# A change to a kernel

A Trainium2 kernel in raw Bass. Each change is traced through the code before it is run; then its result is given, and at the end why.

## The inputs

From the reference program:

~~~python
D_MODEL = 2048
BATCH = 1
SEQ = 256
DEPTH = 1
N_Q_HEADS = 16
N_KV_HEADS = 4
HEAD_DIM = 64
WINDOW = 128
ATTN_BLOCK = 128
N_BUCKETS = 32
MAX_DISTANCE = 128
GLA_HEADS = 4
GLA_DK = D_MODEL // 2 // GLA_HEADS
GLA_DV = D_MODEL // GLA_HEADS
GLA_LOWRANK = 16
GLA_NORMALIZER = 16.0
GLA_CHUNK = 64
D_FF = 5632
CONV_WIDTH = 3
EPS = 1e-6
NEG_INF = -1e30
ATTN_Q_W = N_Q_HEADS * HEAD_DIM
ATTN_KV_W = N_KV_HEADS * HEAD_DIM
GLA_K_W = GLA_HEADS * GLA_DK
GLA_V_W = GLA_HEADS * GLA_DV
IN_SPLITS = (ATTN_Q_W, ATTN_KV_W, ATTN_KV_W, GLA_K_W, GLA_K_W, GLA_V_W, GLA_V_W, GLA_LOWRANK, D_MODEL, D_MODEL)
D_IN = sum(IN_SPLITS)
kernel_name = "hybrid_swa_sink_gla_convffn_adaln"
_drawn_inputs = setup_inputs
def setup_inputs(seed: int = 0) -> dict:
    key = jax.random.key(seed)
    ks = jax.random.split(key, 24)
    f32 = jnp.float32
    L, D = DEPTH, D_MODEL
    def nrm(k, shape, scale):
        return jax.random.normal(k, shape, f32) * scale
    return {
        "x": nrm(ks[0], (BATCH, SEQ, D), 1.0),
        "c": nrm(ks[1], (BATCH, D), 1.0),
        "rel_bias_table": nrm(ks[2], (N_BUCKETS, N_Q_HEADS), 0.5),
        "w_ada": nrm(ks[3], (L, D, 6 * D), D ** -0.5),
        "b_ada": nrm(ks[4], (L, 6 * D), 0.02),
        "norm1_gain": 1.0 + nrm(ks[5], (L, D), 0.02),
        "w_in": nrm(ks[6], (L, D, D_IN), D ** -0.5),
        "q_norm_gain": 1.0 + nrm(ks[7], (L, HEAD_DIM), 0.02),
        "k_norm_gain": 1.0 + nrm(ks[8], (L, HEAD_DIM), 0.02),
        "attn_sinks": nrm(ks[9], (L, N_Q_HEADS), 0.5),
        "w_gk_up": nrm(ks[10], (L, GLA_LOWRANK, GLA_K_W), GLA_LOWRANK ** -0.5),
        "b_gk": nrm(ks[11], (L, GLA_K_W), 0.02),
        "gla_norm_gain": 1.0 + nrm(ks[12], (L, GLA_DV), 0.02),
        "w_branch_attn": nrm(ks[13], (L, ATTN_Q_W, D), ATTN_Q_W ** -0.5),
        "w_branch_gla": nrm(ks[14], (L, GLA_V_W, D), GLA_V_W ** -0.5),
        "w_out": nrm(ks[15], (L, D, D), D ** -0.5),
        "norm2_gain": 1.0 + nrm(ks[16], (L, D), 0.02),
        "w_ffn_up": nrm(ks[17], (L, D, 2 * D_FF), D ** -0.5),
        "ffn_conv_w": nrm(ks[18], (L, CONV_WIDTH, 2 * D_FF), CONV_WIDTH ** -0.5),
        "ffn_conv_b": nrm(ks[19], (L, 2 * D_FF), 0.02),
        "w_ffn_down": nrm(ks[20], (L, D_FF, D), D_FF ** -0.5),
    }
def setup_inputs(seed=0):
    import zlib
    import numpy as np
    out = dict(_drawn_inputs(seed))
    spreads = {}
    factors = {'norm1_gain': 5.208,
     'q_norm_gain': 8.0,
     'k_norm_gain': 8.0,
     'attn_sinks': 200.0,
     'b_gk': 8.0,
     'gla_norm_gain': 8.0,
     'norm2_gain': 14.109,
     'ffn_conv_b': 16.573,
     'rel_bias_table': 5.2}
    for name, (base, spread) in spreads.items():
        noise = np.random.default_rng([zlib.crc32(name.encode()), seed]).standard_normal(out[name].shape)
        drawn = base * np.exp(spread * noise) if base else spread * noise
        out[name] = __import__('jax').numpy.asarray(drawn.astype(out[name].dtype))
    for name, factor in factors.items():
        out[name] = (out[name] * factor).astype(out[name].dtype)
    return out
~~~

## The kernel

This version passes the check below. Parts that the changes do not touch are left out, as marked.

~~~python
from contextlib import ExitStack
import numpy as np
import concourse.bass as bass
from concourse import mybir
F32 = mybir.dt.float32
F32R = mybir.dt.float32r
ALU = mybir.AluOpType
ACT = mybir.ActivationFunctionType
AX = mybir.AxisListType
ds = bass.ds
P = 128
D = 2048
T = 256
KT = D // P
NB = 512
NT = NB // P
HQ, HKV, DH = 16, 4, 64
NBUCKETS, MAXDIST = 32, 128
GH, DK, DV, LR, CH = 4, 256, 512, 16, 64
FF = 5632
FT = FF // P
# ... lines 22 to 24 left out
C_AQ, C_AKV, C_GQ, C_GV, C_GR, C_GLR = 0, 1024, 1536, 3584, 5632, 7680
C_GA, C_GB = 7696, 9744
# ... lines 27 to 29 left out
ADA_W = 1024
ADA_COLS = ADA_W // P
U_GA3 = 24
U_QKV = 32
# ... lines 34 to 36 left out
U_MERGE = 152
MERGE_UNITS = 8 + 4 + 8
U_WOUT = U_MERGE + 4 * MERGE_UNITS
U_UP = U_WOUT + 32
UP_STEPS = FF // NB
# ... lines 42 to 49 stand in the diff
GATE2_FIRST = 12
def one_hot_distances():
# ... lines 52 to 58 left out
def gate2_tile(d):
    if GATE2_FIRST <= d < GATE2_FIRST + KT:
# ... lines 61 to 66 stand in the diff
    def at(self, k=0):
        return self.base + k if self.i is None else self.i * self.per + (self.base + k)
    def slot(self, k):
# ... lines 70 to 75 left out
        self.eng, self.sem, self.n, self.i, self.per = eng, sem, 0, None, 0
# ... lines 77 to 88 left out
def layer(nc, x, c, rel, w_ada, b_ada, g1, w_in, qg, kg, sinks, wgk, bgk, ggla, wba, wbg, wo, g2,
# ... lines 90 to 100 left out
    x_t = x[0].rearrange("(t p) n -> p t n", p=P)
# ... lines 102 to 104 left out
    def sb(name, at, shape, dt=F32):
        return nc.alloc_sbuf_tensor_at(name, shape, dt, offset=base + int(at * KB))
    h_hi = sb("h_hi", 0, [P, KT, T], F32R)
    h_lo = sb("h_lo", 16, [P, KT, T], F32R)
    x1 = sb("x1", 0, [P, 2, D])
    h2 = sb("h2", 16, [P, KT, 2, T], F32R)
    early = sb("early", 32, [P, EARLY, 2, NB])
    gv = sb("gv", 32, [P, GH, 2, DV])
    yg_lo = sb("yg_lo", 32, [P, KT, T], F32R)
    bias = sb("bias", 48, [P, HQ, 2 * P])
    yg_hi = sb("yg_hi", 48, [P, KT, T], F32R)
    xnT = sb("xnT", 64, [P, KT, T])
# ... lines 117 to 130 left out
    rel_rows = sb("rel_rows", 130, [HQ, P])
    hr = sb("hr", 107, [P, NT, T])
# ... lines 133 to 138 left out
    p0 = sb("p0", 122, [P, NT, P])
    pt = sb("pt", 124, [P, 3, NB])
# ... lines 141 to 147 stand in the diff
    m_lo = sb("m_lo", 104, [P, KT, T], F32R)
    eg = sb("eg", 104, [P, 2, T])
# ... lines 150 to 177 left out
    colacc = sb("colacc", 200, [P, 2, NB])
# ... lines 179 to 185 left out
    ident = sb("ident", 204, [P, P])
    ones = sb("ones", 204.5, [P, P])
# ... lines 188 to 190 left out
    a1, a2 = small("a1", 2, 88, [P, KT]), small("a2", 2, 104, [P, KT])
    cact, snk = small("cact", 3, 88, [P, KT]), small("snk", 3, 104, [P, HQ])
# ... lines 193 to 195 left out
    mod = small("mod", 4, 120, [P, 96])
# ... lines 197 to 203 left out
    psum = nc.alloc_psum_tensor("ps", [P, 8, NB], F32)
    ps = psum[:, 0:4].rearrange("p (b c) (j t) -> p b (c j) t", b=2, t=T)
    b4 = psum[:, 4]
    b56 = psum[:, 5:7].rearrange("p c (j t) -> p (c j) t", t=T)
    b7 = psum[:, 7]
# ... lines 209 to 220 left out
    with ExitStack() as ctx:
        def sem(name):
            return ctx.enter_context(nc.semaphore(name))
# ... lines 224 to 227 left out
        used = sem("used")
# ... lines 229 to 238 left out
        early_full = [sem(f"early_full{i}") for i in range(EARLY)]
        col_done, col_sum, col_taken = sem("col_done"), sem("col_sum"), sem("col_taken")
        xahi_done, xa_ready = sem("xahi_done"), sem("xa_ready")
        ga_out, ga_saved, ga_in = sem("ga_out"), sem("ga_saved"), sem("ga_in")
        diag_ready, ga_row, ga_added, siga_done = sem("diag_ready"), sem("ga_row"), sem("ga_added"), sem("siga_done")
        cact_ready = sem("cact_ready")
        rel_ps, rel_sb, rel_out, bias_in, bias_ready = (
            sem("rel_ps"), sem("rel_sb"), sem("rel_out"), sem("bias_in"), sem("bias_ready"))
        snk_ps, snk_ready = sem("snk_ps"), sem("snk_ready")
        wgl_hi_done, wgl_ready = sem("wgl_hi_done"), sem("wgl_ready")
        hr_done, hhi_done, h_ready = sem("hr_done"), sem("hhi_done"), sem("h_ready")
        qk_sq, qk_sum, qk_rstd, k_ready, k_swapped = (
            sem("qk_sq"), sem("qk_sum"), sem("qk_rstd"), sem("k_ready"), sem("k_swapped"))
# ... lines 252 to 259 stand in the diff
        at_zero = sem("at_zero")
        o_ps, osq_done, osq_sum, oss_ps, rsg_ready = sem("o_ps"), sem("osq_done"), sem("osq_sum"), sem("oss_ps"), sem("rsg_ready")
# ... lines 262 to 268 stand in the diff
            sem("lo_half"), sem("cv0"), sem("cv_done"), sem("sil_done"), sem("gf_done"), sem("ghi_done"), sem("g_ready"))
        down_half, outs_ready, stored = sem("down_half"), sem("outs_ready"), sem("stored")
# ... lines 271 to 273 left out
        def _(sp):
            def load(u, k, src):
                if u.base + k >= SLOTS:
                    sp.wait_ge(lo_done, u.at(k - SLOTS + 1))
                sp.dma_start(stage[:, u.slot(k)], src).then_inc(stage_full[u.slot(k)], 16)
            def load_rows(a, k, src, kt, col, to=ada):
                if a.base + k >= ADA_SLOTS:
                    sp.wait_ge(ada_done, a.at(k - ADA_SLOTS + 1))
                col = slice(col, col + ADA_W)
                rows = src[:, kt, col] if isinstance(kt, int) else src[:, ds(kt, 1), col].rearrange("p k n -> p (k n)")
                sp.dma_start(to[:, a.slot(k)], rows).then_inc(ada_full[a.slot(k)], 16)
            def load_mod(e, k, to=ada):
                load_rows(Run(KT * e), k, ada_k, k, MOD_TILE[e] * P, to)
            def load_early(n):
# ... lines 288 to 294 stand in the diff
                    k, col = n // 3, C_GA + n % 3 * NB
# ... lines 296 to 302 stand in the diff
                sp.dma_start(ga_dram[b], ga_sb[:, b]).then_inc(ga_saved, 16)
            def store(b, t):
# ... lines 305 to 313 left out
            for t in range(2):
                sp.dma_start(x_tok[:, t], x_t[:, t]).then_inc(x_in[t], 16)
            for n in range(8):
# ... lines 317 to 337 stand in the diff
                    sp.dma_start(vrows[104:112, 1, :], rows(bgk[0], P)).then_inc(vec_in, 16)
                    sp.dma_start(vrows[112:116, 1, :], rows(ggla[0], P)).then_inc(vec_in, 16)
                    for half in range(2):
                        cols = slice(half * DH, (half + 1) * DH)
                        sp.dma_start(vrows[116:117, 1, cols], qg).then_inc(vec_in, 16)
                        sp.dma_start(vrows[117:118, 1, cols], kg).then_inc(vec_in, 16)
# ... lines 344 to 346 left out
                    sp.dma_start(hot[:], onehot).then_inc(misc_in, 16)
# ... lines 348 to 394 stand in the diff
            def two_by_two(unit0, views, col0, e, src, src_col):
                with sp.Fori(0, 2) as i:
                    for b in range(2):
                        u = Run(unit0 + 8 * b, i, 16)
                        a = Run(KT * e + 4 * b, i, 8)
# ... lines 400 to 406 left out
            for i in range(4):
# ... lines 408 to 426 left out
                if i == 0:
                    sp.wait_ge(yg_ready, 4)
                    gate_bias(gate1[:], 2 * KT).then_inc(gate1_in, 16)
            kt = 0
            for b in range(4):
# ... lines 432 to 440 stand in the diff
            with sp.Fori(0, UP_STEPS) as i:
# ... lines 442 to 445 left out
            for b in range(4):
                for k in range(DOWN_UNITS):
                    load(Run(U_DOWN + b * DOWN_UNITS), k, dn_u[k][:, :, b * NB:(b + 1) * NB])
                    n = gate2_tile(b * DOWN_UNITS + k)
                    if n == 0:
                        sp.wait_ge(used, U_DOWN)
                        gate_bias(gate2[:], 5 * KT).then_inc(gate2_in, 16)
# ... lines 453 to 506 left out
        def _(act):
            own = Own(act, act_own)
            def hi(u, k):
                act.wait_ge(stage_full[u.slot(k)], u.landed(k))
                if u.base + k >= SLOTS:
                    act.wait_ge(used, u.at(k - SLOTS + 1))
                act.activation(w_hi[:, u.slot(k)], stage[:, u.slot(k)], ACT.Copy).then_inc(hi_done, 1)
# ... lines 514 to 517 left out
            act.activation(cact[:], V_C, ACT.Silu).then_inc(cact_ready, 1)
# ... lines 519 to 525 left out
            act.activation(x_tok[:, 1], x_tok[:, 1], ACT.Copy, scale=rs1[:, 1:2]).then_inc(xs_act, 1)
            for n, (dst, src) in enumerate(((xnT[:, 0:4], ps[:, 0]), (xnT[:, 4:8], ps[:, 1]), (xnT[:, 8:12], b56),
                                            (xnT[:, 12:14], b4.rearrange("p (a t) -> p a t", a=2)),
                                            (xnT[:, 14:16], b7.rearrange("p (a t) -> p a t", a=2)))):
                act.wait_ge(x_tr, n + 1)
# ... lines 531 to 547 stand in the diff
                    act.wait_ge(x_tr, 5)
                act.activation(ga_sb[:, b], out2, ACT.Copy).then_inc(ga_out, 1)
# ... lines 550 to 554 left out
            for q in range(1, 4):
                for k in range(6 * q - 3, 6 * q + 3):
# ... lines 557 to 565 stand in the diff
            hi(u, 27)
            ga_away(2, ps_tok[:, 1], 24)
            hi(u, 28)
# ... lines 569 to 596 stand in the diff
                    hi(u, k)
                tiles = 2 if b == 0 else 4
                act.wait_ge(used, done)
# ... lines 600 to 603 left out
                sums = ps[:, 0] if b else b7.rearrange("p (j t) -> p j t", j=2)
# ... lines 605 to 615 left out
            def decays(h):
                act.activation(eg[:], lg[:, 2 * h:2 * h + 2], ACT.Exp, scale=1 / 16).then_inc(gla_exp, 1)
                act.activation(en[:], lg[:, 2 * h:2 * h + 2], ACT.Exp, scale=-1 / 16).then_inc(gla_exp, 1)
            def cross_decays(h):
                act.wait_ge(gla_arg, h + 1)
                act.activation(kx[:], kx[:], ACT.Exp, scale=1 / 16).then_inc(gla_exp, 1)
# ... lines 622 to 743 left out
            with act.Fori(0, UP_STEPS) as i:
                for b, cv in enumerate((cva, cvb)):
# ... lines 746 to 748 left out
                    for k in range(8):
                        hi(u, 8 + AHEAD + k)
                        if k == 0:
                            act.wait_ge(ps_free[1 - b], i + (16 + b))
                            for j in range(NT):
                                col = i * NT + (b * FT + j)
                                act.activation(cv[:, j], up[:, j], ACT.Identity,
                                               scale=vec[:, 4, ds(col, 1)], bias=vec[:, 1, ds(col, 1)]).then_inc(cv0, 1)
# ... lines 757 to 768 left out
        def _(dve):
            own = Own(dve, dve_own)
            TT, TS, STT = dve.tensor_tensor, dve.tensor_scalar, dve.scalar_tensor_tensor
            def lo(u, k):
                dve.wait_ge(hi_done, u.at(k + 1))
                TT(w_lo[:, u.slot(k)], stage[:, u.slot(k)], w_hi[:, u.slot(k)].bitcast(F32), ALU.subtract).then_inc(lo_done, 1)
            def times_c(a, k, kt, to=acc, first=False, tiles=ada, by=cact):
# ... lines 776 to 781 left out
                else:
                    STT(out=to[:], in0=tiles[:, a.slot(k)], scalar=cc, in1=to[:], op0=ALU.mult, op1=ALU.add).then_inc(ada_done, 1)
            def clear_acc():
                own(dve.memset(acc[:], 0.0))
            def take_mod(e):
                dve.wait_ge(mod_red, e + 1)
                m = slice(MOD_TILE[e], MOD_TILE[e] + ADA_COLS)
                TT(mod[:, m], modp, V_BADA[:, m], ALU.add).then_inc(mod_ready, 1)
# ... lines 790 to 792 left out
            def take_gate(e, dst, half, banks):
# ... lines 794 to 796 left out
                TT(dst[:, hi_cols], banks[1], dst[:, hi_cols], ALU.add).then_inc(mod_ready, 1)
            dve.wait_ge(vec_tr, 1)
            dve.tensor_copy(vec[:, 0], b7[:, 0:P]).then_inc(vec_ready, 1)
            dve.wait_ge(vec_ready, 1)
            own(STT(out=b1[:], in0=V_BADA[:, KT:2 * KT], scalar=1.0, in1=V_G1, op0=ALU.add, op1=ALU.mult))
            dve.wait_ge(cact_ready, 1)
            u = Run(0)
            def columns(n):
                quarter, part = n // 8, n % 8
                dve.wait_ge(early_full[part], 16 * (quarter + 1))
                for r in range(2):
# ... lines 808 to 814 stand in the diff
                        STT(out=to, in0=early[:, part, r], scalar=cact[:, kt:kt + 1], in1=to, op0=ALU.mult, op1=ALU.add).then_inc(col_done, 1)
            def take_scale(q):
                tiles = slice(4 * q, 4 * q + 4)
                dve.wait_ge(col_sum, q + 1)
                own(TT(a1[:, tiles], b4[:, 0:4], V_G1[:, tiles], ALU.mult))
                TT(a1[:, tiles], a1[:, tiles], b1[:, tiles], ALU.add).then_inc(col_taken, 1)
            def take_shift(q):
# ... lines 822 to 852 stand in the diff
            lo(u, 0)
# ... lines 854 to 937 stand in the diff
                    lo(u, k)
                dve.wait_ge(qk_rstd, b + 1)
                if b == 0:
                    STT(out=kT[:], in0=ps[:, 0, 0:2], scalar=V_KG, in1=rstd[:, 0:2], op0=ALU.mult, op1=ALU.mult).then_inc(k_ready, 1)
                    dve.tensor_copy(vt[:], ps[:, 0, 2:4]).then_inc(ps_free[0], 1)
                else:
# ... lines 944 to 950 stand in the diff
                    u = Run(U_GQK + 8 * b, i, 16)
                    a = Run(4 * b, i, 8)
                    for k in range(AHEAD, 8 + AHEAD):
                        lo(u, k)
                        if k < 8:
# ... lines 956 to 963 stand in the diff
                last = cum[:, :, :, CH - 1:CH]
                q3 = qx[:].rearrange("p t (c j) -> p t c j", j=CH)
                own(TT(kx[:].rearrange("p t (c j) -> p t c j", j=CH), last[:, :, 0:3].broadcast_to([P, 2, 3, CH]),
                       cum[:, :, 0:3], ALU.subtract))
                own(TT(q3[:, :, 0:3:2], cum[:, :, 2:4], last[:, :, 1:3].broadcast_to([P, 2, 2, CH]), ALU.add))
                TT(q3[:, :, 1:2], q3[:, :, 2:3], last[:, :, 1:2].broadcast_to([P, 2, 1, CH]), ALU.add).then_inc(gla_arg, 1)
            def decayed(h):
# ... lines 971 to 977 left out
                STT(out=qx[:, :, 2 * CH:3 * CH], in0=qv[:, :, 3 * CH:T], scalar=DK ** -0.5, in1=qx[:, :, 2 * CH:3 * CH], op0=ALU.mult, op1=ALU.mult).then_inc(gla_ready, 1)
            def attended_lo(g):
                dve.wait_ge(yahi_done, g + 1)
                TT(ya_lo[:, 2 * g:2 * g + 2].rearrange("p t (n q) -> p t n q", n=2),
                   b7.rearrange("p (n t q) -> p t n q", n=2, t=2),
                   ya_hi[:, 2 * g:2 * g + 2].rearrange("p t (n q) -> p t n q", n=2).bitcast(F32), ALU.subtract).then_inc(ya_ready, 1)
# ... lines 984 to 1068 left out
            for i in range(4):
# ... lines 1070 to 1100 left out
                TT(mrg2[:], ps_tok[:, (1 + n) % 2], sig_b[:], ALU.mult).then_inc(ps_free[(1 + n) % 2], 1)
                dve.wait_ge(ps_free[n % 2], merged_free(n + 1))
                dve.wait_ge(ps_free[(1 + n) % 2], merged_free(n + 2))
                TT(mrg[:], mrg[:], mrg2[:], ALU.add).then_inc(mrg_ready, 1)
# ... lines 1105 to 1112 left out
            for b in range(4):
                par = (1 + b) % 2
                cols = slice(b * NB, (b + 1) * NB)
                u = Run(U_WOUT + 8 * b)
                for k in range(AHEAD, 7 + AHEAD):
# ... lines 1118 to 1122 left out
                        merged_lo(3)
                    if b == 3 and k == AHEAD + 5:
# ... lines 1125 to 1131 stand in the diff
                dve.wait_ge(ps_free[par], 14 + (b + 1) // 2)
                TT(x1[:, :, cols], gated[:], x1[:, :, cols], ALU.add).then_inc(x1_done, 1)
                dve.wait_ge(x1_done, b + 1)
                lo(u, 7 + AHEAD)
            dve.wait_ge(x1sq_done, 8)
            dve.tensor_reduce(rs2[:], ssq[:], AX.X, ALU.add).then_inc(n2_sum, 1)
# ... lines 1138 to 1142 left out
            def h2_f(pair):
                if pair >= 2:
                    dve.wait_ge(h2_ready, pair - 1)
                dve.wait_ge(xn2_tr, pair // 2 + 1)
# ... lines 1147 to 1150 left out
            def h2_lo_of(pair):
                dve.wait_ge(h2f, pair + 1)
                dve.wait_ge(h2hi_done, pair + 1)
# ... lines 1154 to 1196 left out
            def block_out(b):
                cols = slice(b * NB, (b + 1) * NB)
# ... lines 1199 to 1224 left out
        def _(pe):
            def mm(out, lhsT, rhs, start, stop=False):
                return pe.matmul(out, lhsT, rhs, start=start, stop=stop, skip_group_check=True)
            def up_unit(u, k, b):
                pe.wait_ge(lo_done, u.at(k + 1))
                s = u.slot(k)
                for q in range(2):
                    kt = 2 * k + q
                    for j in range(NT):
                        cols = slice(j * P, (j + 1) * P)
# ... lines 1235 to 1238 left out
            def token_unit(u, k, out2, xh, xl, last, half_done=None):
# ... lines 1240 to 1244 left out
                for q, t in order:
                    kt = 2 * k + q
                    tok = slice(t * P, (t + 1) * P)
# ... lines 1248 to 1253 left out
            def unit(u, k, par, xh, xl, last, kind="feature"):
                pe.wait_ge(lo_done, u.at(k + 1))
                s = u.slot(k)
                for q in range(2):
                    kt = 2 * k + q
                    end = last and q == 1
                    if kind in ("feature", "keys+values"):
                        for j in range(NT if kind == "feature" else 2):
                            cols = slice(j * P, (j + 1) * P)
# ... lines 1263 to 1266 left out
                    if kind == "keys+values":
                        for t in range(2):
                            o = ps[:, par, 2 + t]
                            tok = slice(t * P, (t + 1) * P)
# ... lines 1271 to 1273 left out
                    if kind == "token":
                        for t in range(2):
                            o = ps_tok[:, par, t]
                            tok = slice(t * P, (t + 1) * P)
                            mm(o, xh[:, kt, tok], w_hi[:, s, q], kt == 0)
                            mm(o, xl[:, kt, tok], w_hi[:, s, q], False)
                            f = mm(o, xh[:, kt, tok], w_lo[:, s, q], False, end)
                f.then_inc(used, 1)
            def free(par, n):
                pe.wait_ge(ps_free[par], n)
            def reduce_mod(e):
                pe.wait_ge(ada_done, (e + 1) * KT)
                if e:
                    pe.wait_ge(mod_ready, e)
                for j in range(ADA_COLS):
# ... lines 1289 to 1299 stand in the diff
                pe.wait_ge(mod_ready, e)
                mm(banks[0], ones[:], sums[:, 0:NB], True, True)
                mm(banks[1], ones[:], sums[:, NB:2 * NB], True, True).then_inc(mod_red, 1)
            pe.wait_ge(consts, 1)
            pe.wait_ge(c_in, 16 * 3)
            pe.transpose(b7[:, 0:P], vrows[:, 0, :], ident[:]).then_inc(vec_tr, 1)
# ... lines 1306 to 1324 left out
            def head_sums(b):
                pe.wait_ge(qk_sq, b + 1)
                if b:
                    free(0, 1)
                if b == 2:
                    pe.wait_ge(qk_rstd, 2)
                for j in range(0, NT if b else 2, 2):
                    dst = ps[:, 0, j:j + 2] if b else b7.rearrange("p (j t) -> p j t", j=2)
                    f = mm(dst, halves[:], sq[:, j:j + 2], True, True)
                f.then_inc(qk_sum, 1)
            def first_unit(n):
                if n < U_GA3:
                    k, b = n // 3, n % 3
                    token_unit(Run(n - k), k, (b56_tok, ps_tok[:, 0], ps_tok[:, 1])[b], h_hi, h_lo, k == 7)
# ... lines 1339 to 1347 stand in the diff
                    pe.wait_ge(xa_ready, n // 3 + 1)
                first_unit(n)
                if n in (4, 10, 16):
                    reduce_early(n // 6 + 1)
                if n == 22:
                    reduce_early(4)
            pe.wait_ge(ga_out, 1)
            for n in range(U_GA3, U_QKV):
                first_unit(n)
                if n == 26:
# ... lines 1358 to 1393 stand in the diff
                for b in range(2):
                    u = Run(U_GQK + 8 * b, i, 16)
# ... lines 1396 to 1404 stand in the diff
                    rows = slice(DH * half, DH * (half + 1))
                    q = qT[rows, 2 * g + t // 2]
                    kk = (kT if g % 2 == half else kS)[rows, g // 2]
                    mm(b56[:, 2 * half + t // 2], q[:, P:2 * P], kk, True, True)
                    o = b7[:, (t // 2) * P:(t // 2 + 1) * P] if half == 0 else b4[:, T + (t // 2) * P:T + (t // 2 + 1) * P]
                    f = mm(o, q[:, 0:P], kk[:, 0:P], True, True)
# ... lines 1411 to 1459 left out
            with pe.Fori(0, 2) as i:
                for b in range(2):
# ... lines 1462 to 1482 left out
                    for j in range(NT):
                        cols = slice(j * P, (j + 1) * P)
# ... lines 1485 to 1535 left out
            for g in range(4):
# ... lines 1537 to 1539 left out
                for j in range(NT):
                    for t in range(2):
                        cols = slice((NT * g + j) * P, (NT * g + j + 1) * P)
# ... lines 1543 to 1584 left out
~~~

## The check

Each version is built for the chip and then run in the instruction-level simulator with its race detector on. The run must end, and the outputs must be finite and agree with the reference within bounds. A version can fail by a data race, a semaphore race, a deadlock, NaN or inf, wrong values, a read of memory that it has not written, or a refusal by the build. The simulator fills memory that was never written with NaN and refuses most reads of bytes that still belong to an earlier tile. The race detector takes semaphore waits and drains, with what follows from them, as order. Queue order serves between TensorE's matmuls and transposes, except in the row-tile case below; on another engine it does not order a compute instruction's write after an earlier compute instruction's read, whatever the distance. It also counts as data races, when nothing orders them, two engines on one PSUM bank and 32-partition quadrant, reads included; two matmuls from different row tiles of one tiling mode into one bank and quadrant; and two Pool instructions in which different Q7 cores both read or both write the same 16 partitions, the cores being counted from each operand's start partition. A wait on an engine's compute instruction covers its earlier compute instructions. Most reads of SBUF or PSUM bytes last written under another tensor's name are refused, padding included.

## Change 1, to the kernel above

~~~diff
--- before.py
+++ after.py
@@ -42,8 +42,9 @@
 U_DOWN = U_UP + 16 * UP_STEPS
 DOWN_UNITS = FT // 2
 UNITS = U_DOWN + 4 * DOWN_UNITS
-QK_STEPS = ((56, 58, 54), (58, 59, 55), (59, 60, 56))
+QK_STEPS = ((55, 56, 52), (56, 58, 54), (58, 60, 56))
 EARLY = 8
+ON_DVE = 2 * (EARLY - 1)
 E_GATE1, E_GATE2 = 4, 8
 MOD_TILE = (None, None, 48, 56, 32, 40, 64, 72, 80, 88)
 WOUT_EXTRA = ((1, 2, 1, 2), (1, 1, 1, 2), (1, 1, 1, 2), ())
@@ -61,6 +62,8 @@
         return d - GATE2_FIRST
     if GATE2_FIRST + KT < d <= GATE2_FIRST + 2 * KT:
         return d - GATE2_FIRST - 1
+def second_unit_of(n):
+    return (n // 3, n % 3) if n < 18 else (6 + n % 2, (n - 18) // 2)
 class Run:
     def __init__(self, base, i=None, per=0):
         self.base, self.i, self.per = base, i, per
@@ -141,7 +144,6 @@
     wgl = sb("wgl", 126, [P, KT, LR])
     wgl_hi = sb("wgl_hi", 127, [P, KT, LR], F32R)
     wgl_lo = sb("wgl_lo", 128, [P, KT, LR], F32R)
-    glr = sb("glr", 129, [P, 2, LR])
     glrT = sb("glrT", 129.25, [LR, T])
     lnp = sb("lnp", 130, [P, 2, T])
     wgk_s = sb("wgk_s", 132, [LR, 8 * P])
@@ -252,8 +254,7 @@
         scored, m_ready, exped, p_ready = sem("scored"), sem("m_ready"), sem("exped"), sem("p_ready")
         p_tr, pt_ready, pv_done, yahi_done, ya_ready = (
             sem("p_tr"), sem("pt_ready"), sem("pv_done"), sem("yahi_done"), sem("ya_ready"))
-        glr_ps, glr_sb, glrT_ps, glrT_sb, z_ps, z_sb = (
-            sem("glr_ps"), sem("glr_sb"), sem("glrT_ps"), sem("glrT_sb"), sem("z_ps"), sem("z_sb"))
+        glr_ps, glrT_sb, z_ps, z_sb = sem("glr_ps"), sem("glrT_sb"), sem("z_ps"), sem("z_sb")
         lnp_ready, lg_ready = sem("lnp_ready"), sem("lg_ready")
         gla_arg, gla_exp, gla_ready = sem("gla_arg"), sem("gla_exp"), sem("gla_ready")
         at_ps, at_sb, at_ready, gvh_ready = sem("at_ps"), sem("at_sb"), sem("at_ready"), sem("gvh_ready")
@@ -262,7 +263,8 @@
         yt_ready, yghi_done, yg_ready = sem("yt_ready"), sem("yghi_done"), sem("yg_ready")
         mrg_ready, m_tr, mhi_done, m_done = sem("mrg_ready"), sem("m_tr"), sem("mhi_done"), sem("m_done")
         gate1_in, gate2_in = sem("gate1_in"), sem("gate2_in")
-        x_back, x1_done, x1sq_done = sem("x_back"), sem("x1_done"), sem("x1sq_done")
+        x_back = [sem(f"x_back{b}") for b in range(4)]
+        x1_done, x1sq_done = sem("x1_done"), sem("x1sq_done")
         n2_sum, n2_rstd, xn2_done, xn2_tr = sem("n2_sum"), sem("n2_rstd"), sem("xn2_done"), sem("xn2_tr")
         h2f, h2hi_done, h2_ready = sem("h2f"), sem("h2hi_done"), sem("h2_ready")
         lo_half, cv0, cv_done, sil_done, gf_done, ghi_done, g_ready = (
@@ -288,7 +290,10 @@
                 quarter, part = n // 8, n % 8
                 col = D + quarter * NB if quarter < 4 else (quarter - 4) * NB
                 if n >= EARLY:
-                    sp.wait_ge(col_done, 2 * (n - EARLY + 1))
+                    if part == EARLY - 1:
+                        sp.wait_ge(col_sum, quarter)
+                    else:
+                        sp.wait_ge(col_done, ON_DVE * (quarter - 1) + 2 * (part + 1))
                 sp.dma_start(early[:, part], ada_k[:, 2 * part:2 * part + 2, col:col + NB]).then_inc(early_full[part], 16)
             def load_first(n):
                 if n < U_GA3:
@@ -296,7 +301,8 @@
                 elif n < U_QKV:
                     k, col = n - U_GA3, C_GA + 3 * NB
                 else:
-                    k, col = (n - U_QKV) // 3, (C_AKV, C_AQ, C_AQ + NB)[(n - U_QKV) % 3]
+                    k, b = second_unit_of(n - U_QKV)
+                    col = (C_AKV, C_AQ, C_AQ + NB)[b]
                 load(Run(0), n, w_in_u[k][:, :, col:col + NB])
             def save_ga(b):
                 sp.wait_ge(ga_out, b + 1)
@@ -317,21 +323,17 @@
                 load_early(n)
             for n in range(3):
                 load_first(n)
-            for q in range(1, 4):
-                load_early(8 * q)
-                load_first(6 * q - 3)
-                load_early(8 * q + 1)
-                load_first(6 * q - 2)
-                load_early(8 * q + 2)
-                load_first(6 * q - 1)
-                load_early(8 * q + 3)
-                load_early(8 * q + 4)
-                load_first(6 * q)
-                load_early(8 * q + 5)
-                load_first(6 * q + 1)
+            for q in range(1, 8):
+                for j in range(6):
+                    load_early(8 * q + j)
+                    load_first(6 * q - 3 + j)
                 load_early(8 * q + 6)
                 load_early(8 * q + 7)
-                load_first(6 * q + 2)
+                if q in (5, 6):
+                    save_ga(q - 5)
+                if q == 7:
+                    save_ga(2)
+                    save_ga(3)
                 if q == 1:
                     sp.dma_start(vrows[0:88, 1, :], rows(conv_b[0], P)).then_inc(vec_in, 16)
                     sp.dma_start(vrows[88:104, 1, :], rows(g2[0], P)).then_inc(vec_in, 16)
@@ -348,47 +350,13 @@
                     sp.dma_start(snkrow[:], sinks).then_inc(misc_in, 16)
                     sp.dma_start(wgl[:], w_in[0, :, C_GLR:C_GLR + LR].rearrange("(k p) n -> p k n", p=P)).then_inc(misc_in, 16)
                     sp.dma_start(wgk_s[:], wgk[0]).then_inc(misc_in, 16)
-            for n in range(5):
-                load_early(32 + n)
-                load_first(21 + n)
-            for n in range(5, 8):
-                load_early(32 + n)
-            load_first(26)
-            for n in range(3):
-                load_early(40 + n)
-                load_first(27 + n)
-            load_early(43)
-            load_early(44)
-            save_ga(0)
-            load_first(30)
-            for n in range(45, 48):
-                load_early(n)
-            load_first(31)
-            save_ga(1)
-            save_ga(2)
-            for s in range(2):
-                load_early(48 + 8 * s)
-                load_first(32 + 6 * s)
-                load_early(49 + 8 * s)
-                load_first(33 + 6 * s)
-                load_early(50 + 8 * s)
-                load_first(34 + 6 * s)
-                load_early(51 + 8 * s)
-                load_early(52 + 8 * s)
-                load_first(35 + 6 * s)
-                load_early(53 + 8 * s)
-                load_first(36 + 6 * s)
-                load_early(54 + 8 * s)
-                load_early(55 + 8 * s)
-                load_first(37 + 6 * s)
-            save_ga(3)
-            for n in range(44, 50):
+            for n in range(45, 55):
                 load_first(n)
             sp.wait_ge(rel_sb, 1)
             sp.dma_start(rel_dram, rel_rows[:].unsqueeze(1).broadcast_to([HQ, P + 1, P])).then_inc(rel_out, 16)
-            for n in range(50, 56):
-                load_first(n)
-            sp.wait_ge(col_done, 8 * KT)
+            load_first(55)
+            sp.wait_ge(col_sum, 8)
+            sp.wait_ge(col_done, 8 * ON_DVE)
             sp.wait_ge(rel_out, 16)
             by_query = bass.AP(rel_dram.tensor, P - 1, [[P - 1, P], [(P + 1) * P, HQ], [1, 2 * P]])
             sp.dma_start(bias[:], by_query).then_inc(bias_in, 16)
@@ -432,9 +400,11 @@
                 u = Run(U_WOUT + 8 * b)
                 for k in range(8):
                     load(u, k, wo_u[k][:, :, b * NB:(b + 1) * NB])
-                    if b == 0 and k == 2:
-                        sp.wait_ge(used, U_WOUT)
-                        sp.dma_start(x1[:], x_t).then_inc(x_back, 16)
+                    if k == (3 if b else 6):
+                        if b == 0:
+                            sp.wait_ge(used, U_WOUT)
+                        cols = slice(b * NB, (b + 1) * NB)
+                        sp.dma_start(x1[:, :, cols], x_t[:, :, cols]).then_inc(x_back[b], 16)
                     for _ in range(WOUT_EXTRA[b][k - 4] if k >= 4 and WOUT_EXTRA[b] else 0):
                         load_mod(7, kt)
                         kt += 1
@@ -531,17 +501,27 @@
                 act.activation(dst, src, ACT.Copy).then_inc(xnT_ready, 1)
             u = Run(0)
             def xa_hi(pair):
+                pairs, slot = slice(2 * pair, 2 * pair + 2), slice(2 * (pair % 2), 2 * (pair % 2) + 2)
                 act.wait_ge(col_taken, pair // 2 + 1)
                 act.wait_ge(xnT_ready, 5)
+                if pair >= 2:
+                    act.wait_ge(xa_ready, pair - 1)
                 for kt in (2 * pair, 2 * pair + 1):
-                    f = act.activation(h_hi[:, kt], xnT[:, kt], ACT.Copy, scale=a1[:, kt:kt + 1])
-                f.then_inc(xahi_done, 1)
+                    f = act.activation(hr[:, kt % 4], xnT[:, kt], ACT.Copy, scale=a1[:, kt:kt + 1])
+                own(f)
+                act.activation(h_hi[:, pairs], hr[:, slot], ACT.Copy).then_inc(xahi_done, 1)
             def h_hi_of(pair):
+                pairs, slot = slice(2 * pair, 2 * pair + 2), slice(2 * (pair % 2), 2 * (pair % 2) + 2)
                 act.wait_ge(col_taken, 4 + pair // 2 + 1)
+                if pair >= 2:
+                    act.wait_ge(h_ready, pair - 1)
+                else:
+                    act.wait_ge(xa_ready, 8)
+                for kt in (2 * pair, 2 * pair + 1):
+                    f = act.activation(hr[:, kt % 4], xnT[:, kt], ACT.Identity, scale=a1[:, kt:kt + 1], bias=mod[:, kt:kt + 1])
+                own(f)
                 act.wait_ge(used, U_GA3 + pair + 1)
-                for kt in (2 * pair, 2 * pair + 1):
-                    f = act.activation(h_hi[:, kt], xnT[:, kt], ACT.Identity, scale=a1[:, kt:kt + 1], bias=mod[:, kt:kt + 1])
-                f.then_inc(hhi_done, 1)
+                act.activation(h_hi[:, pairs], hr[:, slot], ACT.Copy).then_inc(hhi_done, 1)
             def ga_away(b, out2, done):
                 act.wait_ge(used, done)
                 if b == 0:
@@ -557,9 +537,8 @@
                     hi(u, k)
                 xa_hi(2 * q)
                 xa_hi(2 * q + 1)
-            for k in range(21, 25):
+            for k in range(21, 26):
                 hi(u, k)
-            hi(u, 25)
             ga_away(0, b56_tok, 22)
             hi(u, 26)
             ga_away(1, ps_tok[:, 0], 23)
@@ -569,28 +548,24 @@
             h_hi_of(0)
             hi(u, 29)
             h_hi_of(1)
-            hi(u, 30)
-            hi(u, 31)
+            for k in range(30, 33):
+                hi(u, k)
             h_hi_of(2)
-            hi(u, 32)
             h_hi_of(3)
-            hi(u, 33)
-            hi(u, 34)
-            hi(u, 35)
+            for k in range(33, 36):
+                hi(u, k)
             ga_away(3, b56_tok, 32)
-            hi(u, 36)
-            hi(u, 37)
+            for k in range(36, 39):
+                hi(u, k)
             h_hi_of(4)
-            hi(u, 38)
             h_hi_of(5)
-            for k in range(39, 44):
+            for k in range(39, 45):
                 hi(u, k)
             h_hi_of(6)
-            hi(u, 44)
             h_hi_of(7)
             act.wait_ge(misc_in, 16 * 5)
             act.activation(wgl_hi[:], wgl[:], ACT.Copy).then_inc(wgl_hi_done, 1)
-            for k in range(45, 56):
+            for k in range(45, 55):
                 hi(u, k)
             for b, (first, end, done) in enumerate(QK_STEPS):
                 for k in range(first, end):
@@ -808,7 +783,7 @@
                     kt = 2 * part + r
                     to = colacc[:, quarter % 2]
                     if n or r:
-                        dve.wait_ge(col_done, 2 * n + r)
+                        dve.wait_ge(col_done, ON_DVE * quarter + kt)
                     if kt == 0:
                         TS(to, early[:, part, r], cact[:, 0:1], None, ALU.mult).then_inc(col_done, 1)
                     else:
@@ -822,31 +797,19 @@
                 tiles = slice(4 * q, 4 * q + 4)
                 dve.wait_ge(col_sum, 4 + q + 1)
                 TT(mod[:, tiles], b4[:, 0:4], V_BADA[:, tiles], ALU.add).then_inc(col_taken, 1)
+            def low_half(pair, there, ready):
+                pairs, slot = slice(2 * pair, 2 * pair + 2), slice(2 * (pair % 2), 2 * (pair % 2) + 2)
+                dve.wait_ge(there, pair + 1)
+                TT(h_lo[:, pairs], hr[:, slot], h_hi[:, pairs].bitcast(F32), ALU.subtract).then_inc(ready, 1)
             def xa_lo(pair):
-                dve.wait_ge(xahi_done, pair + 1)
-                dve.wait_ge(col_taken, pair // 2 + 1)
-                for kt in (2 * pair, 2 * pair + 1):
-                    f = STT(out=h_lo[:, kt], in0=xnT[:, kt], scalar=a1[:, kt:kt + 1], in1=h_hi[:, kt].bitcast(F32), op0=ALU.mult, op1=ALU.subtract)
-                f.then_inc(xa_ready, 1)
+                low_half(pair, xahi_done, xa_ready)
             def h_of(pair):
-                dve.wait_ge(col_taken, 4 + pair // 2 + 1)
-                if pair >= 2:
-                    dve.wait_ge(h_ready, pair - 1)
-                for j in range(2):
-                    kt = 2 * pair + j
-                    f = TS(hr[:, kt % 4], xnT[:, kt], a1[:, kt:kt + 1], mod[:, kt:kt + 1], ALU.mult, ALU.add)
-                f.then_inc(hr_done, 1)
-                dve.wait_ge(hr_done, pair + 1)
-                dve.wait_ge(hhi_done, pair + 1)
-                for j in range(2):
-                    kt = 2 * pair + j
-                    f = TT(h_lo[:, kt], hr[:, kt % 4], h_hi[:, kt].bitcast(F32), ALU.subtract)
-                f.then_inc(h_ready, 1)
+                low_half(pair, hhi_done, h_ready)
             for n in range(3):
                 columns(n)
             dve.wait_ge(n1_rstd, 1)
             TS(x_tok[:, 0], x_tok[:, 0], rs1[:, 0:1], None, ALU.mult).then_inc(xs_dve, 1)
-            for n in range(3, 8):
+            for n in range(3, 7):
                 columns(n)
             take_scale(0)
             xa_lo(0)
@@ -854,84 +817,41 @@
             xa_lo(1)
             lo(u, 1)
             lo(u, 2)
-            for q in range(1, 4):
+            for q in range(1, 8):
                 columns(8 * q)
-                if q > 1:
+                if 1 < q < 5:
                     xa_lo(2 * q - 2)
-                lo(u, 6 * q - 3)
-                if q > 1:
                     xa_lo(2 * q - 1)
-                columns(8 * q + 1)
-                lo(u, 6 * q - 2)
-                columns(8 * q + 2)
-                lo(u, 6 * q - 1)
-                columns(8 * q + 3)
-                columns(8 * q + 4)
-                lo(u, 6 * q)
-                columns(8 * q + 5)
-                lo(u, 6 * q + 1)
-                columns(8 * q + 6)
-                columns(8 * q + 7)
-                lo(u, 6 * q + 2)
-                take_scale(q)
-            columns(32)
-            xa_lo(6)
-            lo(u, 21)
-            xa_lo(7)
-            for n in range(1, 5):
-                columns(32 + n)
-                lo(u, 21 + n)
-            for n in range(5, 8):
-                columns(32 + n)
-            lo(u, 26)
-            take_shift(0)
-            for n in range(3):
-                columns(40 + n)
-                lo(u, 27 + n)
-            columns(43)
-            h_of(0)
-            columns(44)
-            lo(u, 30)
-            h_of(1)
-            for n in range(45, 48):
-                columns(n)
-            lo(u, 31)
-            take_shift(1)
+                elif q > 5:
+                    h_of(2 * q - 10)
+                    h_of(2 * q - 9)
+                for j in range(6):
+                    lo(u, 6 * q - 3 + j)
+                    if q == 5 and j in (2, 3):
+                        h_of(j - 2)
+                    columns(8 * q + 1 + j)
+                if q < 4:
+                    take_scale(q)
+                else:
+                    take_shift(q - 4)
             dve.wait_ge(vec_tr, 5)
             own(dve.tensor_copy(vec[:, 1, 0:118], b7[:, 0:118]))
             own(dve.tensor_copy(vec[:, 2, 0:88], b7[:, P:P + 88]))
             own(dve.tensor_copy(vec[:, 3, 0:88], b7[:, 2 * P:2 * P + 88]))
             dve.tensor_copy(vec[:, 4, 0:88], b7[:, 3 * P:3 * P + 88]).then_inc(vec_ready, 1)
-            for s in range(2):
-                h_of(2 + 2 * s)
-                columns(48 + 8 * s)
-                lo(u, 32 + 6 * s)
-                columns(49 + 8 * s)
-                h_of(3 + 2 * s)
-                lo(u, 33 + 6 * s)
-                columns(50 + 8 * s)
-                lo(u, 34 + 6 * s)
-                columns(51 + 8 * s)
-                columns(52 + 8 * s)
-                lo(u, 35 + 6 * s)
-                columns(53 + 8 * s)
-                lo(u, 36 + 6 * s)
-                columns(54 + 8 * s)
-                columns(55 + 8 * s)
-                lo(u, 37 + 6 * s)
-                take_shift(2 + s)
-            dve.wait_ge(rel_ps, 1)
-            dve.tensor_copy(rel_rows[:], b7[0:HQ, 0:P]).then_inc(rel_sb, 1)
-            dve.wait_ge(snk_ps, 1)
-            dve.tensor_copy(snk[:], b7[:, P:P + HQ]).then_inc(snk_ready, 1)
+            lo(u, 45)
             h_of(6)
-            lo(u, 44)
-            lo(u, 45)
+            lo(u, 46)
             h_of(7)
             dve.wait_ge(wgl_hi_done, 1)
             TT(wgl_lo[:], wgl[:], wgl_hi[:].bitcast(F32), ALU.subtract).then_inc(wgl_ready, 1)
-            for k in range(46, 56):
+            for k in range(47, 55):
                 lo(u, k)
+                if k == 51:
+                    dve.wait_ge(rel_ps, 1)
+                    dve.tensor_copy(rel_rows[:], b7[0:HQ, 0:P]).then_inc(rel_sb, 1)
+                    dve.wait_ge(snk_ps, 1)
+                    dve.tensor_copy(snk[:], b7[:, P:P + HQ]).then_inc(snk_ready, 1)
             clear_acc()
             for b, (first, end, done) in enumerate(QK_STEPS):
                 for k in range(first, end):
@@ -944,7 +864,7 @@
                     dst = qT[:, 4 * (b - 1):4 * b]
                     STT(out=dst, in0=ps[:, 1] if b == 1 else b56, scalar=V_QG, in1=rstd[:], op0=ALU.mult, op1=ALU.mult).then_inc(ps_free[b % 2], 1)
             dve.wait_ge(glr_ps, 1)
-            dve.tensor_copy(glr[:], b4[:, T:T + 2 * LR].rearrange("p (a n) -> p a n", a=2)).then_inc(glr_sb, 1)
+            dve.tensor_copy(glrT[:], b4[0:LR, T:2 * T]).then_inc(glrT_sb, 1)
             dve.wait_ge(ga_saved, 16 * 4)
             with dve.Fori(0, 2) as i:
                 for b in range(2):
@@ -956,8 +876,6 @@
                             times_c(a, k - 4, i * 8 + (4 * b + k - 4), by=mod)
                     dve.wait_ge(used, u.at(8))
                     TS(gqk[:, ds(i * 8 + 4 * b, 4)], ps[:, (1 + b) % 2], 1.0, None, ALU.mult).then_inc(ps_free[(1 + b) % 2], 1)
-            dve.wait_ge(glrT_ps, 2)
-            dve.tensor_copy(glrT[:], b4[0:LR, T:2 * T]).then_inc(glrT_sb, 1)
             take_ga_col(0)
             def exponents(h):
                 cum = lg[:, 2 * h:2 * h + 2].rearrange("p t (c j) -> p t c j", j=CH)
@@ -1125,7 +1043,7 @@
                         take_mod(7)
                         dve.wait_ge(mod_ready, 8)
                         own(STT(out=a2[:], in0=mod[:, 4 * KT:5 * KT], scalar=1.0, in1=V_G2, op0=ALU.add, op1=ALU.mult))
-                dve.wait_ge(x_back, 16)
+                dve.wait_ge(x_back[b], 16)
                 dve.wait_ge(mod_ready, 6)
                 dve.wait_ge(used, u.at(8))
                 TT(gated[:], ps_tok[:, par], gate1[:, cols].unsqueeze(1).broadcast_to([P, 2, NB]), ALU.mult).then_inc(ps_free[par], 1)
@@ -1289,11 +1207,15 @@
                     f = mm(b4[:, j:j + 1], acc[:, j * P:(j + 1) * P], ones[:, 0:1], True, True)
                 f.then_inc(mod_red, 1)
             def reduce_early(q):
-                pe.wait_ge(col_done, (q + 1) * KT)
                 if q:
                     pe.wait_ge(col_taken, q)
+                pe.wait_ge(early_full[EARLY - 1], 16 * (q + 1))
                 for j in range(NT):
-                    f = mm(b4[:, j:j + 1], colacc[:, q % 2, j * P:(j + 1) * P], ones[:, 0:1], True, True)
+                    for r in range(2):
+                        mm(b4[:, j:j + 1], early[:, EARLY - 1, r, j * P:(j + 1) * P], cact[:, ON_DVE + r:ON_DVE + r + 1], j == 0 and r == 0)
+                pe.wait_ge(col_done, (q + 1) * ON_DVE)
+                for j in range(NT):
+                    f = mm(b4[:, j:j + 1], colacc[:, q % 2, j * P:(j + 1) * P], ones[:, 0:1], False, True)
                 f.then_inc(col_sum, 1)
             def spread_mod(e, sums, banks):
                 pe.wait_ge(ada_done, (e + 1) * KT)
@@ -1339,9 +1261,10 @@
                 else:
                     token_unit(Run(U_GA3), n - U_GA3, b56_tok, h_hi, h_lo, n == U_QKV - 1)
             def second_unit(n):
-                k, b = n // 3, n % 3
+                k, b = second_unit_of(n)
                 unit(Run(U_QKV + n - k), k, b, h_hi, h_lo, k == 7, "feature" if b else "keys+values")
             pe.wait_ge(xnT_ready, 5)
+            pe.wait_ge(cact_ready, 1)
             reduce_early(0)
             for n in range(U_GA3):
                 if n % 3 == 0:
@@ -1358,36 +1281,35 @@
                     pe.wait_ge(vec_in, 16 * 11)
                     for m, r in enumerate((118, 88, 88, 88)):
                         pe.transpose(b7[:, m * P:m * P + r], vrows[0:r, 1 + m, :], ident[0:r, 0:r]).then_inc(vec_tr, 1)
-                if n == 27:
+                if n == 28:
                     reduce_early(5)
             for n in range(24):
-                if n % 3 == 0:
-                    pe.wait_ge(h_ready, n // 3 + 1)
+                k, b = second_unit_of(n)
+                pe.wait_ge(h_ready, k + 1)
                 if n < 3:
                     pe.wait_ge(ga_out, n + 2)
                 second_unit(n)
-                if n == 1:
+                if n == 2:
                     reduce_early(6)
-                if n == 5:
+                if n == 8:
+                    reduce_early(7)
+                if n == 16:
                     pe.wait_ge(misc_in, 16 * 5)
                     pe.wait_ge(vec_ready, 2)
                     mm(b7[0:HQ, 0:P], relt[:], hot[:], True, True).then_inc(rel_ps, 1)
                     mm(b7[:, P:P + HQ], ones[0:1, :], snkrow[:], True, True).then_inc(snk_ps, 1)
-                if n == 7:
-                    reduce_early(7)
-            pe.wait_ge(snk_ready, 1)
-            head_sums(0)
+                if n == 20:
+                    pe.wait_ge(snk_ready, 1)
+                    head_sums(0)
+                if n == 22:
+                    head_sums(1)
             pe.wait_ge(wgl_ready, 1)
             pe.wait_ge(col_taken, 8)
-            for t in range(2):
-                if t:
-                    head_sums(1)
-                tok = slice(t * P, (t + 1) * P)
-                o = b4[:, T + t * LR:T + (t + 1) * LR]
-                for kt in range(KT):
-                    mm(o, h_hi[:, kt, tok], wgl_hi[:, kt], kt == 0)
-                    mm(o, h_lo[:, kt, tok], wgl_hi[:, kt], False)
-                    f = mm(o, h_hi[:, kt, tok], wgl_lo[:, kt], False, kt == KT - 1)
+            o = b4[0:LR, T:2 * T]
+            for kt in range(KT):
+                mm(o, wgl_hi[:, kt], h_hi[:, kt], kt == 0)
+                mm(o, wgl_hi[:, kt], h_lo[:, kt], False)
+                f = mm(o, wgl_lo[:, kt], h_hi[:, kt], False, kt == KT - 1)
             f.then_inc(glr_ps, 1)
             head_sums(2)
             with pe.Fori(0, 2) as i:
@@ -1396,9 +1318,6 @@
                     free((1 + b) % 2, i + (1 + b))
                     for k in range(8):
                         unit(u, k, (1 + b) % 2, h_hi, h_lo, k == 7)
-            pe.wait_ge(glr_sb, 1)
-            for t in range(2):
-                pe.transpose(b4[0:LR, T + t * P:T + (t + 1) * P], glr[:, t], ident[:]).then_inc(glrT_ps, 1)
             def scores(g):
                 for t in range(NT):
                     half = t % 2
~~~

### Trace

1. The hunks in order:
   - QK_STEPS is renumbered, and `ON_DVE = 14` and `second_unit_of` are new.
   - `glr`, `glr_sb` and `glrT_ps` go.
   - `x_back` becomes four semaphores.
   - `load_early` gets two kinds of reuse wait, and the SP load order becomes one loop over q.
   - The bias DMA waits on `col_sum` and `col_done`; x1 is reloaded by column block.
   - ACT now writes `hr` (4 slots) and then `h_hi`, and the `hi` order changes.
   - DVE `columns` covers parts 0..6; `low_half` replaces two routines; the DVE order and the rel/snk copies move.
   - `glrT` is copied straight from bank 4, before the Fori.
   - PE `reduce_early` takes part 7 itself; the QKV unit order changes, `head_sums(0)` and `head_sums(1)` move inside, and the glr matmul is turned round.

2. Column sums. Per quarter, DVE issues parts 0..6, two increments each: 14. For n=8, kt=0 the wait `ON_DVE * quarter + kt` is 14, the end of quarter 0; for n=62, r=1 it is 98+13=111. The refill of part p waits for `ON_DVE * (quarter - 1) + 2 * (part + 1)`: n=8 needs 2, n=14 needs 14. Both count exactly. Part 7 is read by PE only, and n=15 waits for `col_sum` 1, which the last matmul of `reduce_early(0)` raises. PE reads slot 7 after `early_full[EARLY - 1]` reaches 16*(q+1), and cact columns 14 and 15 after the added `cact_ready` wait.

3. Does one start flag serve four columns of bank 4? The first matmul (j=0, r=0) writes 128 partitions. The Trainium skill's PSUM page says that such a matmul clears the bits of the whole 2 KiB bank on the quadrants written. Column 0 is then set; columns 1..3 overwrite at r=0 and add at r=1, and colacc adds with start False. No other matmul of PE stands between. The bank is free: for q >= 1 `col_taken >= q` is waited for before the first of them, and for q = 0 `xnT_ready` 5 is. Sound.

4. colacc has two halves. `columns(8q)` rewrites the half that `reduce_early(q-2)` read. DVE passed `take_scale` or `take_shift` for q-2, which waited for `col_sum` q-1. Closed.

5. `hr` handoff. Pair p uses slots 2*(p%2) and the next. ACT pair 2 waits for `xa_ready` 1, pair 7 for 6; in the second round pairs 0 and 1 wait for `xa_ready` 8, pairs 2..7 for `h_ready` p-1. Each is raised by the DVE subtract that read the slot, or for pair 0 of the second round by the one after it. `own(f)` stands between ACT's write of hr and its Copy. Is h_hi overwritten under PE? `act.wait_ge(used, U_GA3 + pair + 1)` precedes the Copy, and h_lo follows through `hhi_done`. Whether bytes 107..111 KB hold something else in the earlier phase rests on left-out allocations; no printed tensor live then lies there.

6. Deadlock, first phase. SLOTS is left out; the AHEAD pattern suggests 4, so `hi(k)` needs used k-3.
   - q=1: `lo(8)` needs used 5, units 0..4; unit 3 needs `xa_ready` 2, already given. PE stops after unit 4 for `col_done` 28, and DVE reaches `columns(14)` without needing unit 5.
   - q=4: `lo(26)` needs used 23; unit 21 needs `xa_ready` 8, given at the top of q=4. PE stops after unit 22 and `columns(38)` frees it.
   - q=5: `lo(29)` waits behind ACT's `h_hi_of(0)`, which needs used 25 and `col_taken` 5; unit 24 needs lo 25. `lo(32)` needs used 29, and PE stops only after unit 28.

7. Deadlock, second phase. q=6: `lo(38)` needs used 35, units 32 to 34, which need `h_ready` 1 and `ga_out` 2, 3 and 4; PE stops after unit 34 for columns up to 54. q=7: `lo(44)` needs used 41; PE stops after unit 40. ACT then does `h_hi_of(6)` and (7), needing `h_ready` 5 and 6, both given by `h_of(4)` and (5) before DVE asks for `lo(45)`. No cycle.

8. Unit order. n=18..23 gives (6,0),(7,0),(6,1),(7,1),(6,2),(7,2), so the blocks end at used 52, 54 and 56, matching QK_STEPS. `Run(U_QKV + n - k)` with k still addresses unit 32+n, and SP loads by the same function. `h_ready` is waited for by k+1 each time: n=19 needs 8.

9. Rel, snk and head sums. DVE after `lo(51)` waits for `rel_ps`, raised after unit 48, which needs lo 49. SP has issued loads through 54 before waiting for `rel_sb`: load 54 needs lo_done 51. PE at n=20 needs `snk_ready` and `qk_sq` 1; ACT needs hi(55), used 52, and load 55 follows the rel DMA. At n=22, `head_sums(1)` writes banks 0 and 1 after `free(0, 1)`, raised by the vt copy, so kT and vt are out. Unit 55 needs lo 56, done in DVE step 0. `head_sums(0)` in bank 7 follows the snk copy. It moves on.

10. glr. The output `b4[0:LR, T:2 * T]` is 16 partitions by 256 columns, from wgl [128,16] and h [128,256]; the shape is wgl.T @ h, which is the transposed form. One start, at kt 0, and `col_taken` 8 has cleared the sums' reader. DVE copies after `glr_ps`.

11. Can the earlier glrT write hurt? glrT spans 129.25 to 130.25 KB and overlaps `rel_rows` at 130, which a DMA reads. Before the copy DVE has done `lo(56)`, which needs load 56, issued after `sp.wait_ge(rel_out, 16)`. Ordered. Later PE writes to bank 4 follow the Fori's `free` waits, whose second-trip increments DVE issues after the copy. wgl_lo ends at 129.

12. bias at 48..64 KB covers early slots 4..7; `col_sum` 8 and `col_done` 112 cover PE and DVE readers. The x1 blocks: block 0 waits for used U_WOUT, the later ones follow it on SP. DVE waits for `x_back[b]` before touching its columns; the load at k=3 of block b needs less lo than DVE has issued by then. One DMA per semaphore, value 16.

13. Weighing: no fault stands. The riskiest new access is ACT's write of hr, closed by `act.wait_ge(xa_ready, pair - 1)` and its `h_ready` twin, with the left-out placement around 107 KB as the residue; next comes PE's read of early slot 7, closed by `sp.wait_ge(col_sum, quarter)`. The forecast is a pass.

Verdict before the run: it passes the check (chance of passing: 80 in 100).

### Result

The version failed with a data race.

~~~text
PsumBankConflict: PSUM bank conflict (core 0): DVE READ(ps) and the earlier PE WRITE(ps) both use PSUM bank 7, partitions 0-31, and nothing orders them: the earlier instruction is PE instruction #927 and engine DVE is only synchronized with PE instructions through #926.
Prior Instruction I-7123 :  PE Matmult out=[dt.float32@ps_set+3712:[[4096, 128], [1, 16]]] in=[dt.float32@snkrow_140_set:[[16, 1], [1, 16]], dt.float32@ones_128_set:[[128, 1], [1, 128]]] start_tensor_calc=True stop_tensor_calc=True tile_size=(32, 128) tile_position=(0, 0)  update:S[snk_ps]++1
Current Instruction I-4206 : DVE TensorCopy wait:S[rel_ps]>=1 out=[dt.float32@rel_rows_73_set:[[128, 16], [1, 128]]] in=[dt.float32@ps_set+3584:[[4096, 16], [1, 128]]]  update:S[rel_sb]++1
~~~

## Trying a fix

The message names DVE's `tensor_copy` of `b7[0:HQ, 0:P]`, I-4206, waiting only for `rel_ps`, and PE instruction #927, I-7123, the `snkrow` matmul that raises `snk_ps`. DVE is synchronized through #926, the `rel_ps` matmul. Both touch bank 7, partitions 0-31, in different columns. Before the change PE ran both matmuls after n == 5 and `reduce_early(7)` after n == 7. DVE's `take_shift(3)` waited for `col_sum` 8, which covered #927. The change moved the pair to n == 16, behind `reduce_early(7)` at n == 8, so that cover is gone. With PE's two matmuls issued back to back, the first copy needs completion of both. Moving the `snk_ps` wait above it supplies this and keeps the new unit order. Bank 4's printed sums and `glr` copy still wait for their last matmul.

~~~diff
--- before.py
+++ after.py
@@ -850,6 +850,6 @@
                 if k == 51:
                     dve.wait_ge(rel_ps, 1)
+                    dve.wait_ge(snk_ps, 1)
                     dve.tensor_copy(rel_rows[:], b7[0:HQ, 0:P]).then_inc(rel_sb, 1)
-                    dve.wait_ge(snk_ps, 1)
                     dve.tensor_copy(snk[:], b7[:, P:P + HQ]).then_inc(snk_ready, 1)
             clear_acc()
~~~

Both bank 7 writes finish before either DVE copy, and PE's `head_sums(0)` still waits for `snk_ready`, so both copies precede its write. PE issues the two matmuls back to back with no wait between, and the second needs nothing from `rel_sb`, so no cycle arises. No count or space changes. The remaining risk is a later fault hidden by this one, such as the earlier use of `hr` at 107 KB; it is likely small. Chance of passing: 85 in 100.

The patched version passed the check.

The run confirms that completion of both matmuls before the first copy clears the message, and it bears out the deadlock forecast; no chip run was made. The patch cures the fault and keeps the new unit order. It gives up only the overlap of the first copy with the snk matmul, which the bank rule forbids anyway. The printed code shows no second place to mend. The pass covers the change as a whole and does not prove each hunk, the earlier use of `hr` included.

## Why change 1 failed

The rule is the check's bank-and-quadrant rule: accesses by two engines to one bank and quadrant, reads included, must be ordered against each other, and disjoint columns do not help. The snk matmul writes all 128 partitions, quadrant 0 included.

The Trainium skill's PSUM page agrees for the chip: a TensorE write beside a VectorE read there raises `PSUM_COLLISION` and can return wrong data, if the two overlap in time. A chip could be harmed (not run).

The trace in hindsight. Step 9 went wrong. It took "DVE after `lo(51)` waits for `rel_ps`, raised after unit 48" only as a deadlock question, followed the queue forward to `snk_ready`, and closed without asking which bank the neighbouring matmul writes. Reading `b7[:, P:P + HQ]` beside `b7[0:HQ, 0:P]` shows one bank, with DVE's wait for `snk_ps` standing after the copy. Step 1 noted that "the rel/snk copies move", yet no step listed what had ordered them before.

Step 13's "no fault stands" is therefore false. The trace named no second fault, and the patched version showed none.

To carry over. When an access to a PSUM bank moves relative to an instruction that another engine waits on, check that each engine's access is still ordered, before or after, against every access by another engine to that bank and quadrant, not only against the write whose columns it reads.
